# A change to a kernel

A Trainium2 kernel in Tile for eight cores. Each change is traced through the code before it is run; then its result is given, and at the end why.

## The inputs

From the reference program:

~~~python
D_MODEL = 1024
BATCH = 1
SEQ = 256
DEPTH = 2
N_BRANCH = 4
BRANCH_WIDTH = 256
SGU_HEADS = 4
SGU_HEAD_DIM = BRANCH_WIDTH // SGU_HEADS
SGU_CHUNK = 128
CONV_WIDTH = 3
POOL_WINDOWS = (2, 4, 8, 16)
POOL_GROUPS = len(POOL_WINDOWS)
POOL_GROUP_DIM = BRANCH_WIDTH // POOL_GROUPS
GLA_HEADS = 4
GLA_DK = 32
GLA_DV = BRANCH_WIDTH // GLA_HEADS
GLA_RANK = 16
GLA_TAU = 16.0
GLA_CHUNK = 64
D_FF = 2816
N_EXPERTS = 8
TOP_K = 2
EPS = 1e-6
A_COLS = 2 * BRANCH_WIDTH
B_COLS = 3 * BRANCH_WIDTH
C_COLS = BRANCH_WIDTH
D_COLS = 2 * GLA_HEADS * GLA_DK + 2 * GLA_HEADS * GLA_DV + GLA_RANK
G_COLS = N_BRANCH * D_MODEL
IN_COLS = A_COLS + B_COLS + C_COLS + D_COLS + G_COLS
SPLITS = (A_COLS, A_COLS + B_COLS, A_COLS + B_COLS + C_COLS, A_COLS + B_COLS + C_COLS + D_COLS)
N_DENSE = (DEPTH + 1) // 2
N_MOE = DEPTH // 2
kernel_name = "hybrid_gated_multimixer_moe_trunk"
~~~

The reference program's inputs, by name, type and shape, before any split over the cores:

~~~text
x: bfloat16 [1, 256, 1024]
norm_mix: bfloat16 [2, 1024]
w_in: bfloat16 [2, 1024, 6416]
b_gate: bfloat16 [2, 4, 1024]
sgu_w: bfloat16 [2, 4, 128, 128]
sgu_b: bfloat16 [2, 4, 128]
sgu_norm: bfloat16 [2, 256]
conv_w: bfloat16 [2, 3, 256]
conv_b: bfloat16 [2, 256]
pool_w: bfloat16 [2, 4, 64, 64]
pool_scale: bfloat16 [2, 256]
gla_wg2: bfloat16 [2, 16, 128]
gla_bg: bfloat16 [2, 128]
gla_norm: bfloat16 [2, 64]
branch_proj: bfloat16 [2, 4, 256, 1024]
w_out: bfloat16 [2, 1024, 1024]
norm_ffn: bfloat16 [2, 1024]
ffn_w1: bfloat16 [1, 1024, 2816]
ffn_w3: bfloat16 [1, 1024, 2816]
ffn_w2: bfloat16 [1, 2816, 1024]
moe_router: bfloat16 [1, 1024, 8]
moe_w1: bfloat16 [1, 8, 1024, 2816]
moe_w3: bfloat16 [1, 8, 1024, 2816]
moe_w2: bfloat16 [1, 8, 2816, 1024]
final_norm: bfloat16 [1024]
~~~

## The kernel

This version passes the check below. Parts that the changes do not touch are left out, as marked.

~~~python
import ml_dtypes
import numpy as np
import concourse.bass as bass
from concourse import mybir
BF = mybir.dt.bfloat16
HF = mybir.dt.float16
F32 = mybir.dt.float32
ACT = mybir.ActivationFunctionType
OP = mybir.AluOpType
AX = mybir.AxisListType
GROUPS = [list(range(8))]
EPS = 1e-6
SH = ("core_a", "core_b", "hbm")
S, D, F = 256, 1024, 2816
FL = F // 8
CAP = 128
A0, B0, C0, D0, G0 = 0, 512, 1280, 1536, 2320
ET = mybir.EngineType
def input_shard_spec():
    return {
        "norm_ffn": (None, SH),
        "final_norm": (SH,),
        "b_gate": (None, None, SH),
        "conv_w": (None, None, SH),
        "conv_b": (None, SH),
        "pool_scale": (None, SH),
        "sgu_norm": (None, SH),
        "branch_proj": (None, None, None, SH),
        "w_out": (None, None, SH),
        "ffn_w1": (None, None, SH),
        "ffn_w3": (None, None, SH),
        "ffn_w2": (None, SH, None),
        "moe_w1": (None, SH, None, None),
        "moe_w3": (None, SH, None, None),
        "moe_w2": (None, SH, None, None),
    }
def _tables():
    p = np.arange(128)[:, None]
    f = np.arange(128)[None, :]
    ident = (p == f).astype(np.float32)
    ones = np.ones((128, 128), np.float32)
    upper = (p <= f).astype(np.float32)
    iota = np.broadcast_to(np.arange(256)[None, :], (128, 256))
    const = np.concatenate([ident, ones, upper, iota], axis=1)
    band = np.zeros((8, 128, 2, 256), np.float32)
    for r in range(8):
        w = 2 << (r // 2)
        m = np.zeros((256, 256), np.float64)
        for a in range(256):
            n = min(a + 1, w)
            m[a - n + 1 : a + 1, a] = 1.0 / n
            m[a, a] -= 1.0
        band[r] = m.reshape(2, 128, 256).transpose(1, 0, 2)
    return const.astype(np.float16), band.astype(np.float16)
def kernel(tc, ins, outs):
    nc = tc.nc
    with tc.manual_schedule(engines={ET.SP, ET.PE, ET.Activation, ET.DVE, ET.Pool}):
        _kernel(tc, nc, ins, outs[0])
def _kernel(tc, nc, ins, out):
    const_np, band_np = _tables()
    const_d = nc.inline_tensor(const_np, name="const_tab")
    band_d = nc.inline_tensor(band_np, name="band_tab")
    sp, act, pe, dve, pool_e = nc.sync, nc.scalar, nc.tensor, nc.vector, nc.gpsimd
    def dep(a, b, sync=False):
        cls = mybir.DependencyClass.Sync if sync else mybir.DependencyClass.NoSync
        tc.add_manual_dep(a.ins, b.ins.name, mybir.DependencyInfo(cls, mybir.DependencyReason.DATA), reason="order")
    pid_s = sp.partition_id()
    pid_g = pool_e.partition_id()
    def flip(q):
        return q + 1 - (q % 2) * 2
    import contextlib
    with contextlib.ExitStack() as st:
        cpool = st.enter_context(tc.sbuf_pool(name="cpool", bufs=1))
        wpool = st.enter_context(tc.sbuf_pool(name="wpool", bufs=1))
        apool = st.enter_context(tc.sbuf_pool(name="apool", bufs=1))
        tpool = st.enter_context(tc.sbuf_pool(name="tpool", bufs=1))
        tf = st.enter_context(tc.sbuf_pool(name="tf", bufs=12))
        tb = st.enter_context(tc.sbuf_pool(name="tb", bufs=7))
        psum = st.enter_context(tc.psum_pool(name="psum", bufs=8))
        def ps(name, dtype=F32):
            return psum.tile([128, 512 if dtype == F32 else 1024], dtype, name=name, tag="ps")
        def tft(name):
            return tf.tile([128, S], F32, name=name, tag="tf")
        stream = []
        def wdma(out_, in_, window=3):
            d = sp.dma_start(out=out_, in_=in_)
            if window and len(stream) >= window:
                dep(d, stream[-window], sync=True)
            stream.append(d)
            return d
        def load_branch_w(l, window):
            w = ins["w_in"][l].rearrange("(k p) n -> p k n", p=128)
            wb = wpool.tile([128, 8, 448], BF, name=f"wb{l}", tag="wb")
            pool_e.memset(wb[:, :, 144:160], 0.0)
            def ld(a, z, src, n=None):
                wdma(wb[:, :, a:z], w[:, :, src if n is None else bass.ds(src, n)], window)
            h, own, oth = pid_s // 2, pid_s * 32, flip(pid_s) * 32
            ld(128, 144, slice(D0 + 768, D0 + 784))
# ... lines 99 to 111 left out
        def make_rep(l):
            rep = wpool.tile([128, 2, 8, 4, 32], BF, name=f"rep{l}", tag="rep")
            for j in range(2):
                src = wb[l][:, :, 192 + 32 * j : 224 + 32 * j].unsqueeze(2).broadcast_to([128, 8, 4, 32])
                (pool_e if l == 0 and j else dve).tensor_copy(rep[:, j], src)
            return rep
        def load_gate_w(l, window):
            w = ins["w_in"][l].rearrange("(k p) n -> p k n", p=128)
            wg = wpool.tile([128, 4, 8, 128], BF, name=f"wg{l}", tag="wg")
            for i in range(4):
                for j in range(2):
                    load_small(1)
                    wdma(
                        wg[:, i, 4 * j : 4 * j + 4], w[:, 4 * j : 4 * j + 4, bass.ds(pid_s * 128 + (G0 + i * D), 128)], window
                    )
            return wg
        def load_proj_w(l, window):
            wp = wpool.tile([128, 8, 128], BF, name=f"wp{l}", tag="wp")
            for i in range(4):
                wdma(wp[32 * i : 32 * i + 32], ins["branch_proj"][l, i].rearrange("(r c) n -> c r n", c=32), window)
            return wp
        def load_out_w(l, window):
            wo = wpool.tile([128, 8, 128], BF, name=f"wo{l}", tag="wo")
            v_ = ins["w_out"][l].rearrange("(k p) n -> p k n", p=128)
            for j in range(2):
                wdma(wo[:, 4 * j : 4 * j + 4], v_[:, 4 * j : 4 * j + 4], window)
            return wo
        x_tok = apool.tile([128, 2, D], BF, name="x_tok", tag="big1")
        const = cpool.tile([128, const_np.shape[1]], HF, name="const")
        sp.dma_start(out=const[:], in_=const_d[:, :])
        for n in range(2):
            sp.dma_start(out=x_tok[:, n], in_=ins["x"][0, n * 128 : n * 128 + 128])
        ident = const[:, 0:128]
        ones = const[:, 128:256]
        upper = const[:, 256:384]
        onup = const[:, 128:384].rearrange("p (a t) -> p a t", a=2)
        iota = const[:, 384:640]
        mh = cpool.tile([128, 2], F32, name="mh")
        dve.memset(mh[:], -0.5)
        warm = cpool.tile([128, 1], F32, name="warm")
        dve.memset(warm[:], 0.0)
        zer = cpool.tile([128, S], F32, name="zer")
        dve.memset(zer[:], 0.0)
        rown = cpool.tile([8, 128], BF, name="rown")
        act.dma_start(out=rown[:], in_=ins["norm_mix"][0].rearrange("(k p) -> k p", p=128))
        rowa = cpool.tile([10, 128], BF, name="rowa")
        rowb = cpool.tile([12, 128], BF, name="rowb")
        rowc = cpool.tile([5, 128], BF, name="rowc")
        wb, wg, wp, wo = [None, None], [None, None], [None, None], [None, None]
        wg2 = cpool.tile([16, 2, 32], BF, name="wg2")
        band = cpool.tile([128, 2, 256], HF, name="band")
        sgw = cpool.tile([128, 2, 128], BF, name="sgw")
        sgb = cpool.tile([1, 2, 128], BF, name="sgb")
        sgn = cpool.tile([128, 2, 32], BF, name="sgn")
        pw = cpool.tile([64, 2, 32], BF, name="pw")
        rt = cpool.tile([128, 8], BF, name="rt")
        oh8 = cpool.tile([128, 8], HF, name="oh8")
        x_own = apool.tile([128, 2, 128], BF, name="x_own")
        wg2r = cpool.tile([16, 2, 4, 32], BF, name="wg2r")
        cx = cpool.tile([128, S + 2], HF, name="cx")
        cs = cpool.tile([128, 2], F32, name="cs")
        halfc = cpool.tile([128, 2, 32], BF, name="halfc")
        ident32 = cpool.tile([128, 128], F32, name="ident32")
        ones32 = cpool.tile([128, 128], F32, name="ones32")
        gq = pool_e
        h2 = pid_g // 2
        with nc.allow_non_contiguous_dma(reason="small parameter loads"):
            gq.dma_start(out=wg2[:], in_=ins["gla_wg2"][:, :, bass.ds(h2 * 32, 32)].rearrange("l r c -> r l c"))
            for l in range(2):
# ... lines 181 to 190 left out
        wb[0] = load_branch_w(0, None)
        pool_e.tensor_copy(ident32[:], ident)
        pool_e.tensor_copy(wg2r[:], wg2[:].unsqueeze(2).broadcast_to([16, 2, 4, 32]))
        with nc.allow_non_contiguous_dma(reason="small parameter loads"):
            gq.dma_start(out=rowb[2:8, 32:64], in_=ins["conv_w"].rearrange("l i c -> (l i) c"))
            gq.dma_start(out=rowb[0:2, 32:64], in_=ins["conv_b"][:, :])
# ... lines 197 to 217 left out
        def load_small(n):
            with nc.allow_non_contiguous_dma(reason="small parameter loads"):
                for _ in range(min(n, len(small))):
                    o_, i_ = small.pop(0)
                    sp.dma_start(out=o_, in_=i_)
        sp.dma_start(out=x_own[:], in_=ins["x"][0][:, bass.ds(pid_s * 128, 128)].rearrange("(n p) d -> p n d", p=128))
        wg[0] = load_gate_w(0, 4)
        load_small(100)
        wp[0] = load_proj_w(0, 4)
        zdum = zer[:].bitcast(HF)
        def keep_warm(n):
            p = ps("pdum")
            for _ in range(n):
                pe.matmul(p[:, 0:512], zdum[:, 0:128], zdum[:, 0:512], start=True, stop=True)
        act.activation(warm[:], warm[:], ACT.Softplus)
        keep_warm(8)
        identb = cpool.tile([128, 128], BF, name="identb")
        dve.tensor_copy(identb[:], ident)
        pta = ps("pta", BF)
        pe.transpose(pta[:, 0:8], rown[:], identb[0:8, 0:8])
        g0f = cpool.tile([128, 8], F32, name="g0f")
        dve.tensor_copy(g0f[:], pta[:, 0:8])
        ss0 = cpool.tile([128, 2], F32, name="ss0")
        junk = apool.tile([128, D], BF, name="junk", tag="junk")
        act.activation(junk[:], x_tok[:, 0], ACT.Square, accum_out=ss0[:, 0:1])
        act.activation(junk[:], x_tok[:, 1], ACT.Square, accum_out=ss0[:, 1:2])
        hT = apool.tile([128, 8, S], HF, name="hT0", tag="xa")
        pts = [ps(f"pt{kk}", BF) for kk in range(2)]
# ... lines 246 to 249 left out
        for k in range(8):
            a = (k % 4) * 256
            if k >= 6:
                act.activation(hT[:, k], pts[k // 4][:, a : a + 256], ACT.Copy, scale=g0f[:, k : k + 1])
            else:
                dve.tensor_scalar(hT[:, k], pts[k // 4][:, a : a + 256], g0f[:, k : k + 1], None, OP.mult)
        def make_r(name, ss):
            r = tpool.tile([128, 6], F32, name=f"r_{name}", tag="r4")
            dve.tensor_scalar(r[:, 0:2], ss, 1.0 / D, EPS, OP.mult, OP.add)
            dve.tensor_scalar(r[:, 4:6], ss, EPS / D, EPS * EPS, OP.mult, OP.add)
            pool_e.tensor_tensor(r[:, 0:2], r[:, 0:2], mh[:], OP.pow)
            dg = tft(f"dg_{name}")
            for n in range(2):
                dve.tensor_scalar(dg[:, n * 128 : n * 128 + 128], ident32[:], r[:, n : n + 1], None, OP.mult)
            dve.tensor_tensor(r[:, 2:4], r[:, 0:2], r[:, 0:2], OP.mult)
            return r, dg
        def make_rb(name, dg):
            p = ps(f"prb_{name}")
            pe.matmul(p[:, 0:S], ones32[:], dg[:], start=True, stop=True)
            rb = tpool.tile([128, S], F32, name=f"rb_{name}", tag="rb")
            act.copy(rb[:], p[:, 0:S])
            return rb
        def allgather(name, src, f, tag=None, dtype=HF):
            ev = apool.tile([128, 8, f], dtype, name=name, tag=tag or name)
            with tc.collective(replica_groups=GROUPS, shared_outs=[ev[:]], sems=1) as cc:
                inc = cc.remote_dma_broadcast_einops(ev[:], src, remote_sem=cc.sems[0], repeat="R p f -> S p R f")
                cc.wait_inc(cc.sems[0], inc, acquire=[ev[:]])
            return ev
        def alltoall(name, part):
            ev = apool.tile([128, 8, S], HF, name=name, tag="ya")
            with tc.collective(replica_groups=GROUPS, shared_outs=[ev[:]], sems=1) as cc:
                inc = cc.remote_dma_broadcast_einops(
                    ev[:].rearrange("p r f -> p (r f)"),
                    part[:].rearrange("p r f -> p (r f)"),
                    remote_sem=cc.sems[0],
                    rearrange="R p (S f) -> S p (R f)",
                )
                cc.wait_inc(cc.sems[0], inc, acquire=[ev[:]])
            return ev
        spin = cpool.tile([128, 1], F32, name="spin")
        def norm_exchange(name, gcol, route=False):
            xg = tb.tile([128, S], HF, name=f"xg_{name}", tag="tb")
            dve.tensor_scalar(xg[:], xres[:], pf[:, gcol : gcol + 1], None, OP.mult)
            sq = tb.tile([128, S], BF, name=f"sq_{name}", tag="tb")
            act.activation(sq[:], xres[:], ACT.Square)
            w_ = 9 if route else 1
            p1 = ps(f"pss_{name}")
            p1v = p1[:, 0 : 2 * w_].rearrange("p (n e) -> p n e", n=2)
            if route:
                ptt = ps("pxt", HF)
                for n in range(2):
                    pe.matmul(p1v[:, n, 1:9], xg[:, n * 128 : n * 128 + 128], rt[:], start=True, stop=True)
                for n in range(2):
                    pe.transpose(ptt[:, n * 128 : n * 128 + 128], xg[:, n * 128 : n * 128 + 128], ident)
                xg = tpool.tile([128, 2, 128], HF, name="xtk")
                dve.tensor_copy(xg[:], ptt[:, 0:256].rearrange("p (n f) -> p n f", n=2))
            for n in range(2):
                pe.matmul(p1v[:, n, 0:1], sq[:, n * 128 : n * 128 + 128], ones[:, 0:1], start=True, stop=True)
            if not route:
                keep_warm(8)
            ss1 = tpool.tile([128, 2, w_], F32, name=f"ss1_{name}", tag="ss1")
            dve.tensor_copy(ss1[:], p1v)
            ssa = apool.tile([128, 8, 2, w_], F32, name=f"ssa_{name}", tag="ssa")
            if route:
                xa = apool.tile([128, 2, 8, 128], HF, name="xta", tag="big1")
            else:
                xa = apool.tile([128, 8, S], HF, name=f"xa_{name}", tag="xa")
            with tc.collective(replica_groups=GROUPS, shared_outs=[xa[:], ssa[:]], sems=2) as cc:
                def send_x():
                    pat = "R p n f -> S p n R f" if route else "R p f -> S p R f"
                    return cc.remote_dma_broadcast_einops(xa[:], xg[:], remote_sem=cc.sems[0], repeat=pat)
                def send_s():
                    return cc.remote_dma_broadcast_einops(ssa[:], ss1[:], remote_sem=cc.sems[1], repeat="R p n f -> S p R n f")
                if route:
# ... lines 324 to 327 left out
                    cc.wait_inc(cc.sems[0], i0, acquire=[xa[:]])
                else:
                    i0 = send_x()
                    i1 = send_s()
# ... lines 332 to 334 left out
            ss = tpool.tile([128, 2, w_], F32, name=f"ss_{name}", tag="ss")
            dve.tensor_reduce(ss[:], ssa[:].rearrange("p r n e -> p n e r"), AX.X, OP.add)
            if route:
                return xa, ss
            r, dg = make_r(name, ss[:, :, 0])
            return xa, r, dg
        scT = cpool.tile([128, 2, S], HF, name="scT")
# ... lines 342 to 344 left out
        def prep_bias():
            ptb = ps("ptb", BF)
            pe.transpose(ptb[:, 0:10], rowa[:], identb[0:10, 0:10])
            hbs = cpool.tile([128, 10], F32, name="hbs")
            dve.tensor_scalar(hbs[:, 0:2], ptb[:, 0:2], -1.0, None, OP.mult)
            dve.tensor_scalar(hbs[:, 2:10], ptb[:, 2:10], 0.5, None, OP.mult)
            return hbs
        pf = cpool.tile([128, 17], F32, name="pf")
        def prep_branch():
# ... lines 354 to 358 left out
            cd = cpool.tile([128, 6, 32], BF, name="cdiag")
# ... lines 360 to 365 left out
            t = cpool.tile([128, 2, 128], BF, name="sgwT")
            dve.tensor_tensor(
                t[:],
                ptb[:, 128:384].rearrange("p (l c) -> p l c", l=2),
                upper.unsqueeze(1).broadcast_to([128, 2, 128]),
                OP.mult,
            )
# ... lines 373 to 375 left out
        def prep_gains():
            ptb = ps("ptd", BF)
            pe.transpose(ptb[:, 0:5], rowc[:], identb[0:5, 0:5])
            dve.tensor_copy(pf[:, 12:17], ptb[:, 0:5])
        hbs = xres = None
        def mixer(l, hT, r, dg):
# ... lines 382 to 384 left out
            def tgroup(name, lhs, m):
                p = ps(name)
                for k in range(8):
                    pe.matmul(p[0:m, 0:S], lhs(k), hT[:, k], start=(k == 0), stop=(k == 7))
                return p
            def rep(j):
                return lambda k: b_rep[:, j, k].rearrange("p a c -> p (a c)")
            y = apool.tile([128, S], HF, name=f"y{l}", tag="y")
            sg = apool.tile([128, 4, S], HF, name=f"sg{l}", tag="sg")
# ... lines 394 to 398 left out
            glr = tpool.tile([16, S], HF, name=f"glr{l}", tag="glr")
# ... lines 400 to 402 left out
            pg = ps(f"pg{l}")
            pe.matmul(pg[:, 0:S], wg2r[:, l].rearrange("p a c -> p (a c)"), glr[:], start=True, stop=True)
            spl = tft(f"spl{l}")
            act.activation(spl[:], pg[:, 0:S], ACT.Softplus, scale=-1.0, bias=hbs[:, l : l + 1])
# ... lines 407 to 409 left out
            for n in range(2):
                for k in range(8):
                    pe.matmul(
                        pvv[:, n], hT[:, k, n * 128 : n * 128 + 128], b[:, k, 256:448], start=(k == 0), stop=(k == 7)
                    )
            pq = tgroup(f"pq{l}", rep(1), 128)
            cum = tft(f"cum{l}")
            dve.tensor_tensor_scan(cum[:], spl[:], zer[:], 0.0, OP.add, OP.add)
            for n in range(1, 4):
                dve.tensor_scalar(cs[32 * n : 32 * n + 32, 0:1], cum[32 * n : 32 * n + 32, 64 * n - 1 : 64 * n], -1.0 / 16, None, OP.mult)
            dve.tensor_scalar(cs[:, 1:2], cs[:, 0:1], -1.0, None, OP.mult)
            vz = tpool.tile([128, 2, 128], HF, name=f"vz{l}", tag="vz")
# ... lines 422 to 428 left out
            vq = tpool.tile([128, 2, 64], F32, name=f"vq{l}", tag="vq")
# ... lines 430 to 432 left out
            if l == 0:
                pool_e.tensor_tensor(sgn[:], sgn[:], halfc[:], OP.mult)
            dve.scalar_tensor_tensor(vq[:], vq[:], C_GG, v, OP.add, OP.mult)
            act.activation(vq[:], vq[:], ACT.Tanh, scale=C_G2 / 2)
            qdec = tft(f"qdec{l}")
            dve.scalar_tensor_tensor(qdec[:], pq[:, 0:S], 32.0**-0.5, e2[:], OP.mult, OP.mult)
            p1 = tgroup(f"p1_{l}", lambda k: b[:, k, 0:128], 128)
            gv = tpool.tile([128, 2, 64], HF, name=f"gv{l}", tag="gv")
            for n in range(2):
                act.activation(gv[:, n], pvv[:, n, 128:192], ACT.Copy, scale=r[:, 2 + n : 3 + n])
            v2 = tpool.tile([128, 2, 64], F32, name=f"v2{l}", tag="v2")
            dve.scalar_tensor_tensor(v2[:], vq[:], 1.0, v, OP.add, OP.mult)
            if l == 0:
                prep_branch()
            p1s = tft(f"p1s{l}")
            dve.tensor_tensor(p1s[:], p1[:, 0:S], rb[:], OP.mult)
            nv = tpool.tile([128, 2], F32, name=f"nv{l}", tag="nv")
            nrm = tpool.tile([128, 2], F32, name=f"nrm{l}", tag="nrm")
            jk = tpool.tile([128, 64], F32, name=f"jk{l}", tag="jk")
# ... lines 452 to 455 left out
            def gate_mm(i):
                return tgroup(f"pgate{l}_{i}", lambda k: g[:, i, k], 128)
            def gate_ev(i, p):
                gs = tft(f"gs{l}_{i}")
                dve.tensor_tensor(gs[:], p[:, 0:S], rb[:], OP.mult)
                c = 2 + 4 * l + i
                act.activation(sg[:, i], gs[:], ACT.Tanh, scale=0.5, bias=hbs[:, c : c + 1])
            pcs = []
            for n in range(4):
                pc = ps(f"pc{l}_{n}")
                pcs.append(pc)
                for s_ in range(n // 2 + 1):
                    m_ = 64 if n % 2 == 0 and s_ == n // 2 else 128
                    pe.matmul(
                        pc[0:m_, s_ * 64 : s_ * 64 + 64],
                        khat[32 * n : 32 * n + 32, s_ * 128 : s_ * 128 + m_],
                        qdec[32 * n : 32 * n + 32, 64 * n : 64 * n + 64],
                        start=True,
                        stop=True,
                        tile_position=(32 * n, 0),
                    )
            dve.tensor_tensor(scT[0:64, 0, 0:64], pcs[0][0:64, 0:64], upper[0:64, 0:64], OP.mult)
            dve.tensor_tensor(scT[:, 0, 64:128], pcs[1][:, 0:64], upper[:, 64:128], OP.mult)
            act.copy(scT[:, 0, 128:192], pcs[2][:, 0:64])
            dve.tensor_tensor(
                scT[:, :, 192:256], pcs[3][:, 0:128].rearrange("p (a t) -> p a t", a=2), onup[:, :, 64:128], OP.mult
            )
            dve.tensor_tensor(scT[0:64, 1, 128:192], pcs[2][0:64, 64:128], upper[0:64, 0:64], OP.mult)
            dve.tensor_tensor(cx[32:64, 2 : S + 2], p1s[32:64], p4s[32:64], OP.mult)
            dve.tensor_scalar(nv[:], nv[:], 1.0 / 256, EPS, OP.mult, OP.add)
            pool_e.tensor_tensor(nv[:], nv[:], mh[:], OP.pow)
            th = tft(f"th{l}")
            act.activation(th[:], p1s[:], ACT.Tanh, scale=0.5)
            pg0 = gate_mm(0)
            po = ps(f"po{l}")
            pe.matmul(po[:, 0:64], scT[:, 0, 0:128], gv[:, 0], start=True, stop=True)
            pe.matmul(po[:, 64:128], scT[:, 0, 128:256], gv[:, 0], start=True, stop=False)
            pe.matmul(po[:, 64:128], scT[:, 1, 128:256], gv[:, 1], start=False, stop=True)
            for n in range(2):
                act.activation(jk[:], po[:, n * 64 : n * 64 + 64], ACT.Square, accum_out=nrm[:, n : n + 1])
            dve.scalar_tensor_tensor(uq[0:32], uq[0:32], C_GG, p1s[0:32], OP.add, OP.mult)
            dve.scalar_tensor_tensor(nrm[:], nrm[:], 1.0 / 64, r[:, 4:6], OP.mult, OP.add)
            pool_e.tensor_tensor(nrm[:], nrm[:], mh[:], OP.pow)
            act.activation(th[0:32], uq[0:32], ACT.Tanh, scale=C_G2 / 2)
# ... lines 500 to 507 left out
            pl = tpool.tile([64, S], HF, name=f"pl{l}", tag="pl")
            act.copy(pl[:], pp[0:64, 0:S])
            vn = tpool.tile([128, 2, 32], HF, name=f"vn{l}", tag="vn")
            for n in range(2):
                dve.scalar_tensor_tensor(vn[:, n], v2[:, n, 0:32], nv[:, n : n + 1], sgn[:, l], OP.mult, OP.mult)
            dve.scalar_tensor_tensor(y[32:64], pcv[32:64, 0:S], pf[32:64, l : l + 1], p1s[64:96], OP.add, OP.mult)
            pm = ps(f"pm{l}")
            for n in range(2):
                pe.matmul(pm[0:32, n * 128 : n * 128 + 128], vn[:, n], sgwT[l], start=True, stop=False)
                pe.matmul(pm[0:32, n * 128 : n * 128 + 128], ones[0:1, 0:32], sgb[:, l], start=False, stop=True)
            ur = tft(f"ur{l}")
            dve.scalar_tensor_tensor(ur[:], th[:], 1.0, p1s[:], OP.add, OP.mult)
            on = tpool.tile([128, 2, 32], HF, name=f"on{l}", tag="on")
            for n in range(2):
                dve.tensor_scalar(on[:, n], po[:, n * 64 : n * 64 + 32], nrm[:, n : n + 1], None, OP.mult)
            pp2 = ps(f"pp2{l}")
            pe.matmul(pp2[64:96, 0:S], pw[:, l], pl[:], start=True, stop=True, tile_position=(0, 64))
            act.activation(y[64:96], pp2[64:96, 0:S], ACT.Copy, scale=pf[64:96, 8 + l : 9 + l])
            po2 = ps(f"po2{l}")
            for n in range(2):
                pe.matmul(po2[96:128, n * 128 : n * 128 + 128], on[:, n], ident, start=True, stop=True, tile_position=(0, 96))
            dve.tensor_scalar(ur[96:128], ur[96:128], pf[96:128, 10 + l : 11 + l], 0.5, OP.mult, OP.mult)
            dve.scalar_tensor_tensor(y[0:32], pm[0:32, 0:S], UFAC, ur[0:32], OP.mult, OP.mult)
# ... lines 531 to 534 left out
            for i in range(2, 4):
                dve.tensor_scalar(sg[:, i], sg[:, i], 1.0, None, OP.add)
            if l == 0:
                xres = apool.tile([128, S], F32, name="xres")
                pt = ps("ptx", BF)
                for n in range(2):
                    pe.transpose(pt[:, n * 128 : n * 128 + 128], x_own[:, n], identb[:])
                act.copy(xres[:], pt[:, 0:256])
                prep_gains()
            keep_warm(2)
# ... lines 545 to 556 left out
            mm = [tb.tile([128, S], HF, name=f"m{l}_{i}", tag="tb") for i in range(4)]
            for i in range(2, 4):
                act.copy(mm[i][:], pj[i][:, 0:S])
            for i in range(2):
                dve.scalar_tensor_tensor(mm[i][:], sg[:, i], 1.0, pj[i][:, 0:S], OP.add, OP.mult)
            for i in range(2, 4):
                dve.tensor_tensor(mm[i][:], mm[i][:], sg[:, i], OP.mult)
            dve.tensor_tensor(mm[0][:], mm[0][:], mm[1][:], OP.add)
            dve.tensor_tensor(mm[2][:], mm[2][:], mm[3][:], OP.add)
            mg = tb.tile([128, S], HF, name=f"mg{l}", tag="tb")
            dve.tensor_tensor(mg[:], mm[0][:], mm[2][:], OP.add)
            keep_warm(8)
            ma = allgather(f"ma{l}", mg[:], S, tag="ma")
            pw_ = ps(f"pwo{l}")
            for rr in range(8):
                pe.matmul(pw_[:, 0:S], wo[l][:, rr], ma[:, rr], start=(rr == 0), stop=(rr == 7))
            dve.scalar_tensor_tensor(xres[:], pw_[:, 0:S], 0.5, xres[:], OP.mult, OP.add)
        UFAC = 0.5
        w1 = wpool.tile([128, 8, FL], BF, name="w1", tag="fw1")
        w3 = wpool.tile([128, 8, FL], BF, name="w3", tag="fw3")
# ... lines 577 to 583 left out
        w2r = wpool.tile([128, 3, D], BF, name="w2r", tag="fw2")
# ... lines 585 to 587 left out
        def fload(n):
            for _ in range(min(n, len(fq))):
                wdma(*fq.pop(0))
        mw1 = wpool.tile([128, 8, F], BF, name="mw1")
        mw3 = wpool.tile([128, 8, F], BF, name="mw3")
# ... lines 593 to 596 left out
        for hf in range(2):
            for j in range(8):
                a, z = hf * 1408, hf * 1408 + 1408
                mlist.append((mw1[:, j, a:z], m1v[:, j, a:z]))
                mlist.append((mw3[:, j, a:z], m3v[:, j, a:z]))
        def mload(n):
            for _ in range(min(n, len(mlist))):
                wdma(*mlist.pop(0))
        reps = [make_rep(0), None]
# ... lines 606 to 613 left out
        def ffn_mm(i, j, m):
            w = (w1, w3)[j]
            p = ps(f"pf{i}{j}")
            for k in range(8):
                pe.matmul(p[0:m, 0:S], w[:, k, i * 128 : i * 128 + m], xa[:, k], start=(k == 0), stop=(k == 7))
            return p
        def ffn_act(i, m, pa, pb_):
            ar = tft(f"ar{i}")
            dve.tensor_tensor(ar[0:m], pa[0:m, 0:S], rb[0:m], OP.mult)
            th = tft(f"fth{i}")
            act.activation(th[0:m], ar[0:m], ACT.Tanh, scale=0.5)
            br = tft(f"br{i}")
            dve.scalar_tensor_tensor(br[0:m], pb_[0:m, 0:S], 0.5, rb[0:m], OP.mult, OP.mult)
            dve.scalar_tensor_tensor(ar[0:m], th[0:m], 1.0, ar[0:m], OP.add, OP.mult)
            av = tb.tile([128, S], HF, name=f"av{i}", tag="tb")
            dve.tensor_tensor(av[0:m], ar[0:m], br[0:m], OP.mult)
            return av
        def ffn_out(i, m, av):
            for d in range(8):
                pe.matmul(
                    pfs[d // 2][:, (d % 2) * 256 : (d % 2) * 256 + 256],
                    w2r[0:m, i, d * 128 : d * 128 + 128],
                    av[0:m],
                    start=(i == 0 and d % 2 == 0),
                    stop=(i == 2 and d % 2 == 1),
                )
# ... lines 640 to 652 left out
        fpart = apool.tile([128, 8, S], HF, name="fpart", tag="big2")
        for q in range(4):
            o_ = fpart[:, 2 * q : 2 * q + 2]
            i_ = pfs[q][:, 0:512].rearrange("p (a t) -> p a t", a=2)
            if q % 2 == 0:
                act.copy(o_, i_)
            else:
                dve.tensor_copy(o_, i_)
        wg[1] = load_gate_w(1, 3)
        wp[1] = load_proj_w(1, 3)
        wo[1] = load_out_w(1, 3)
        fin = alltoall("fin", fpart)
        act.activation(warm[:], warm[:], ACT.Softplus)
        keep_warm(8)
        po = ps("pffn")
        for rr in range(8):
            pe.matmul(po[:, 0:S], ident, fin[:, rr], start=(rr == 0), stop=(rr == 7))
        dve.tensor_tensor(xres[:], xres[:], po[:, 0:S], OP.add)
        xa, r, dg = norm_exchange("m1", 13)
        mload(100)
        mixer(1, xa, r, dg)
        xta, lgs = norm_exchange("f1", 15, route=True)
        mw2 = []
        for i, t in enumerate(("mw2_0", "mw2_1", "fw1", "fw3", "fw2", "wb", "rep", "wg")):
            a, z = (i * 3, min(22, i * 3 + 3)) if t != "rep" else (18, 20)
            if t == "wg":
                a, z = 20, 22
            t = wpool.tile([128, z - a, D], BF, name=f"mw2_{i}", tag=t)
            for q in range(z - a):
                wdma(t[:, q], m2v[:, a + q])
                mw2.append(t[:, q])
        rs = tpool.tile([128, 2], F32, name="rs")
        dve.tensor_scalar(rs[:], lgs[:, :, 0], 1.0 / D, EPS, OP.mult, OP.add)
        pool_e.tensor_tensor(rs[:], rs[:], mh[:], OP.pow)
        lg = lgs[:, :, 1:9]
        lgm = tpool.tile([128, 2, 8], F32, name="lgm")
        dve.tensor_tensor(lgm[:], lg, oh8[:].unsqueeze(1).broadcast_to([128, 2, 8]), OP.mult)
        own = tpool.tile([128, 2], F32, name="own")
        dve.tensor_reduce(own[:], lgm[:], AX.X, OP.add)
        top = tpool.tile([128, 2, 8], F32, name="top")
        wk = tpool.tile([128, 2, 8], F32, name="wk")
        cmb = tpool.tile([128, 2], F32, name="cmb")
        msk = tpool.tile([128, 2], F32, name="msk")
        mskb = tpool.tile([128, 2], HF, name="mskb")
        for n in range(2):
            dve.max(top[:, n], lg[:, n, 0:8])
        dve.tensor_tensor(msk[:], own[:], top[:, :, 1], OP.is_ge)
        dve.tensor_copy(mskb[:], msk[:])
        dve.tensor_tensor(wk[:, :, 0], own[:], top[:, :, 0], OP.subtract)
        dve.tensor_tensor(wk[:, :, 1], top[:, :, 1], top[:, :, 0], OP.subtract)
        for n in range(2):
            dve.tensor_scalar(wk[:, n, 0:2], wk[:, n, 0:2], rs[:, n : n + 1], None, OP.mult)
        act.activation(wk[:, :, 2:4], wk[:, :, 0:2], ACT.Exp)
        dve.tensor_scalar(wk[:, :, 4], wk[:, :, 3], 1.0, None, OP.add)
        dve.reciprocal(wk[:, :, 4], wk[:, :, 4])
        dve.tensor_tensor(cmb[:], wk[:, :, 2], wk[:, :, 4], OP.mult)
        dve.tensor_tensor(cmb[:], cmb[:], msk[:], OP.mult)
        pos_p = ps("ppos")
        pe.matmul(pos_p[:, 0:1], upper, mskb[:, 0:1], start=True, stop=True)
        pe.matmul(pos_p[:, 1:2], ones, mskb[:, 0:1], start=True, stop=False)
        pe.matmul(pos_p[:, 1:2], upper, mskb[:, 1:2], start=False, stop=True)
        pos = tpool.tile([128, 2], F32, name="pos")
        dve.tensor_scalar(pos[:], pos_p[:, 0:2], -1.0, None, OP.add)
        sr = tpool.tile([128, 2, CAP], HF, name="sr")
        sc = tpool.tile([128, 2, CAP], HF, name="sc")
        rm = tpool.tile([128, 2], F32, name="rm")
        dve.tensor_tensor(rm[:], rs[:, 0:2], msk[:], OP.mult)
        for n in range(2):
            dve.tensor_scalar(sr[:, n], iota[:, 0:CAP], pos[:, n : n + 1], rm[:, n : n + 1], OP.is_equal, OP.mult)
            dve.tensor_scalar(sc[:, n], iota[:, 0:CAP], pos[:, n : n + 1], cmb[:, n : n + 1], OP.is_equal, OP.mult)
        he = apool.tile([128, 8, CAP], HF, name="he", tag="junk")
        xtf = xta[:].rearrange("p n r f -> p n (r f)")
        for k4 in range(2):
            pge = ps(f"pge{k4}")
            for a in range(4):
                k = k4 * 4 + a
                for n in range(2):
                    pe.matmul(
                        pge[:, a * 128 : a * 128 + 128],
                        xtf[:, n, k * 128 : k * 128 + 128],
                        sr[:, n],
                        start=(n == 0),
                        stop=(n == 1),
                    )
            o_ = he[:, k4 * 4 : k4 * 4 + 4]
            i_ = pge[:, 0:512].rearrange("p (a c) -> p a c", a=4)
            if k4 == 0:
                dve.tensor_copy(o_, i_)
            else:
                act.copy(o_, i_)
        pct = ps("pct", HF)
        for n in range(2):
            pe.transpose(pct[0:CAP, n * 128 : n * 128 + 128], sc[:, n], ident)
        cT = tpool.tile([CAP, S], HF, name="cT")
        dve.tensor_scalar(cT[:], pct[0:CAP, 0:S], 0.5, None, OP.mult)
        ae0 = apool.tile([128, 16, CAP], HF, name="ae0", tag="hT")
        ae1 = apool.tile([128, 6, CAP], HF, name="ae1")
        ae = [ae0[:, i] if i < 16 else ae1[:, i - 16] for i in range(22)]
        for i in range(22):
            pa = ps(f"pea{i}")
            for k in range(8):
                pe.matmul(pa[:, 0:CAP], mw1[:, k, i * 128 : i * 128 + 128], he[:, k], start=(k == 0), stop=(k == 7))
            pb_ = ps(f"peb{i}")
            for k in range(8):
                pe.matmul(pb_[:, 0:CAP], mw3[:, k, i * 128 : i * 128 + 128], he[:, k], start=(k == 0), stop=(k == 7))
            sl = tpool.tile([128, CAP], F32, name=f"esl{i}", tag=f"esl{i % 2}")
            act.activation(sl[:], pa[:, 0:CAP], ACT.Tanh, scale=0.5)
            dve.scalar_tensor_tensor(sl[:], sl[:], 1.0, pa[:, 0:CAP], OP.add, OP.mult)
            dve.tensor_tensor(ae[i], sl[:], pb_[:, 0:CAP], OP.mult)
        ye = apool.tile([CAP, D], HF, name="ye", tag="sg")
        py = [ps("py0"), ps("py1")]
        for i, j in [(i, j) for i in range(14) for j in range(2)] + [(i, j) for j in range(2) for i in range(14, 22)]:
            pe.matmul(py[j][0:CAP, 0:512], ae[i], mw2[i][:, j * 512 : j * 512 + 512], start=(i == 0), stop=(i == 21))
        dve.tensor_copy(ye[:, 0:512], py[0][0:CAP, 0:512])
        act.copy(ye[:, 512:1024], py[1][0:CAP, 0:512])
        part = apool.tile([128, 8, S], HF, name="part", tag="big2")
        for m2 in range(4):
            pq = ps(f"psc{m2}")
            for a in range(2):
                m = m2 * 2 + a
                pe.matmul(pq[:, a * 256 : a * 256 + 256], ye[:, m * 128 : m * 128 + 128], cT[:], start=True, stop=True)
            o_ = part[:, m2 * 2 : m2 * 2 + 2]
            i_ = pq[:, 0:512].rearrange("p (a t) -> p a t", a=2)
            if m2 % 2 == 0:
                dve.tensor_copy(o_, i_)
            else:
                act.copy(o_, i_)
        pr_all = alltoall("pr_all", part)
        keep_warm(8)
        pf_ = ps("pfin")
        for r in range(8):
            pe.matmul(pf_[:, 0:S], ident, pr_all[:, r], start=(r == 0), stop=(r == 7))
        dve.tensor_tensor(xres[:], xres[:], pf_[:, 0:S], OP.add)
        xg = tb.tile([128, S], HF, name="xgf", tag="tb")
        dve.tensor_scalar(xg[:], xres[:], pf[:, 16:17], None, OP.mult)
        sq = tb.tile([128, S], BF, name="sqf", tag="tb")
        act.activation(sq[:], xres[:], ACT.Square)
        ptx = ps("ptf", HF)
        for n in range(2):
            pe.transpose(ptx[:, n * 128 : n * 128 + 128], xg[:, n * 128 : n * 128 + 128], ident)
        pss = ps("pssf")
        for n in range(2):
            pe.matmul(pss[:, n : n + 1], sq[:, n * 128 : n * 128 + 128], ones[:, 0:1], start=True, stop=True)
        pay = tpool.tile([128, 130], F32, name="pay")
        dve.tensor_copy(pay[:, 0:128].bitcast(HF), ptx[:, 0:256])
        act.copy(pay[:, 128:130], pss[:, 0:2])
        pa_all = allgather("pa_all", pay[:], 130, tag="ma", dtype=F32)
        ssf = tpool.tile([128, 2], F32, name="ssf")
        dve.tensor_reduce(ssf[:], pa_all[:, :, 128:130].rearrange("p r n -> p n r"), AX.X, OP.add)
        rf = tpool.tile([128, 2], F32, name="rf")
        dve.tensor_scalar(rf[:], ssf[:], 1.0 / D, EPS, OP.mult, OP.add)
        pool_e.tensor_tensor(rf[:], rf[:], mh[:], OP.pow)
        ot = apool.tile([128, 2, 8, 128], BF, name="ot", tag="big1")
        dve.tensor_scalar(ot[:, 0], pa_all[:, :, 0:64].bitcast(HF), rf[:, 0:1], None, OP.mult)
        act.activation(ot[:, 1, 0:4], pa_all[:, 0:4, 64:128].bitcast(HF), ACT.Copy, scale=rf[:, 1:2])
        dve.tensor_scalar(ot[:, 1, 4:8], pa_all[:, 4:8, 64:128].bitcast(HF), rf[:, 1:2], None, OP.mult)
        for n in range(2):
            (sp if n == 0 else act).dma_start(
                out=out[0, n * 128 : n * 128 + 128, :], in_=ot[:, n].rearrange("p r f -> p (r f)")
            )
~~~

## The check

Each version is built for the chip and then run in the instruction-level simulator with its race detector on. The run must end, and the outputs must be finite and agree with the reference within bounds. A version can fail by a data race, a semaphore race, a deadlock, NaN or inf, wrong values, a read of memory that it has not written, or a refusal by the build. The simulator fills memory that was never written with NaN and refuses most reads of bytes that still belong to an earlier tile. Tile gives a tile its slot at its first write; tiles of one tag take their slots in the order in which the code first writes them, while other ready work may be reordered; a deadlock over slots is found when the kernel is built.

## Change 1, to the kernel above

~~~diff
--- before.py
+++ after.py
@@ -16,6 +16,7 @@
 CAP = 128
 A0, B0, C0, D0, G0 = 0, 512, 1280, 1536, 2320
 ET = mybir.EngineType
+I32 = mybir.dt.int32
 def input_shard_spec():
     return {
         "norm_ffn": (None, SH),
@@ -698,6 +699,50 @@
             dve.max(top[:, n], lg[:, n, 0:8])
         dve.tensor_tensor(msk[:], own[:], top[:, :, 1], OP.is_ge)
         dve.tensor_copy(mskb[:], msk[:])
+        pos_p = ps("ppos")
+        pe.matmul(pos_p[:, 2:3], ones, mskb[:, 0:1], start=True, stop=False)
+        pe.matmul(pos_p[:, 2:3], ones, mskb[:, 1:2], start=False, stop=True)
+        pe.matmul(pos_p[:, 0:1], upper, mskb[:, 0:1], start=True, stop=True)
+        pe.matmul(pos_p[:, 1:2], ones, mskb[:, 0:1], start=True, stop=False)
+        pe.matmul(pos_p[:, 1:2], upper, mskb[:, 1:2], start=False, stop=True)
+        pos = tpool.tile([128, 2], F32, name="pos")
+        dve.tensor_scalar(pos[:], pos_p[:, 0:2], -1.0, None, OP.add)
+        cnt = tpool.tile([128, 2], I32, name="cnt")
+        dve.tensor_scalar(cnt[:, 0:1], pos_p[:, 2:3], 1.0, float(CAP), OP.max, OP.min)
+        dve.tensor_copy(cnt[:, 1:2], pos_p[:, 2:3])
+        sr = tpool.tile([128, 2, CAP], HF, name="sr")
+        sc = tpool.tile([128, 2, CAP], HF, name="sc")
+        rm = tpool.tile([128, 2], F32, name="rm")
+        dve.tensor_tensor(rm[:], rs[:, 0:2], msk[:], OP.mult)
+        def one_hot(out_, p_, w_):
+            for n in range(2):
+                dve.tensor_scalar(out_[:, n], iota[:, 0:CAP], p_[:, n : n + 1], w_[:, n : n + 1], OP.is_equal, OP.mult)
+        one_hot(sr, pos, rm)
+        ncol = pe.value_load(cnt[0:1, 0:1], min_val=1, max_val=CAP)
+        shape = pe.shape_register(0)
+        pe.move_shape([shape], [[(1, ncol)]])
+        he = apool.tile([128, 8, CAP], BF, name="he", tag="junk")
+        xtf = xta[:].rearrange("p n r f -> p n (r f)")
+        def gather(sel):
+            for k4 in range(4):
+                pge = ps("pge")
+                for a in range(2):
+                    k = k4 * 2 + a
+                    for n in range(2):
+                        pe.matmul(
+                            pge[:, a * CAP : a * CAP + CAP],
+                            xtf[:, n, k * 128 : k * 128 + 128],
+                            sel[:, n],
+                            start=(n == 0),
+                            stop=(n == 1),
+                        )
+                o_ = he[:, k4 * 2 : k4 * 2 + 2]
+                i_ = pge[:, 0 : 2 * CAP].rearrange("p (a c) -> p a c", a=2)
+                if k4 % 2 == 0:
+                    dve.tensor_copy(o_, i_)
+                else:
+                    act.copy(o_, i_)
+        gather(sr)
         dve.tensor_tensor(wk[:, :, 0], own[:], top[:, :, 0], OP.subtract)
         dve.tensor_tensor(wk[:, :, 1], top[:, :, 1], top[:, :, 0], OP.subtract)
         for n in range(2):
@@ -707,76 +752,72 @@
         dve.reciprocal(wk[:, :, 4], wk[:, :, 4])
         dve.tensor_tensor(cmb[:], wk[:, :, 2], wk[:, :, 4], OP.mult)
         dve.tensor_tensor(cmb[:], cmb[:], msk[:], OP.mult)
-        pos_p = ps("ppos")
-        pe.matmul(pos_p[:, 0:1], upper, mskb[:, 0:1], start=True, stop=True)
-        pe.matmul(pos_p[:, 1:2], ones, mskb[:, 0:1], start=True, stop=False)
-        pe.matmul(pos_p[:, 1:2], upper, mskb[:, 1:2], start=False, stop=True)
-        pos = tpool.tile([128, 2], F32, name="pos")
-        dve.tensor_scalar(pos[:], pos_p[:, 0:2], -1.0, None, OP.add)
-        sr = tpool.tile([128, 2, CAP], HF, name="sr")
-        sc = tpool.tile([128, 2, CAP], HF, name="sc")
-        rm = tpool.tile([128, 2], F32, name="rm")
-        dve.tensor_tensor(rm[:], rs[:, 0:2], msk[:], OP.mult)
-        for n in range(2):
-            dve.tensor_scalar(sr[:, n], iota[:, 0:CAP], pos[:, n : n + 1], rm[:, n : n + 1], OP.is_equal, OP.mult)
-            dve.tensor_scalar(sc[:, n], iota[:, 0:CAP], pos[:, n : n + 1], cmb[:, n : n + 1], OP.is_equal, OP.mult)
-        he = apool.tile([128, 8, CAP], HF, name="he", tag="junk")
-        xtf = xta[:].rearrange("p n r f -> p n (r f)")
-        for k4 in range(2):
-            pge = ps(f"pge{k4}")
-            for a in range(4):
-                k = k4 * 4 + a
-                for n in range(2):
-                    pe.matmul(
-                        pge[:, a * 128 : a * 128 + 128],
-                        xtf[:, n, k * 128 : k * 128 + 128],
-                        sr[:, n],
-                        start=(n == 0),
-                        stop=(n == 1),
-                    )
-            o_ = he[:, k4 * 4 : k4 * 4 + 4]
-            i_ = pge[:, 0:512].rearrange("p (a c) -> p a c", a=4)
-            if k4 == 0:
-                dve.tensor_copy(o_, i_)
-            else:
-                act.copy(o_, i_)
-        pct = ps("pct", HF)
-        for n in range(2):
-            pe.transpose(pct[0:CAP, n * 128 : n * 128 + 128], sc[:, n], ident)
+        one_hot(sc, pos, cmb)
         cT = tpool.tile([CAP, S], HF, name="cT")
-        dve.tensor_scalar(cT[:], pct[0:CAP, 0:S], 0.5, None, OP.mult)
+        def combine_matrix():
+            pct = ps("pct", HF)
+            for n in range(2):
+                pe.transpose(pct[0:CAP, n * 128 : n * 128 + 128], sc[:, n], ident)
+            dve.tensor_scalar(cT[:], pct[0:CAP, 0:S], 0.5, None, OP.mult)
         ae0 = apool.tile([128, 16, CAP], HF, name="ae0", tag="hT")
         ae1 = apool.tile([128, 6, CAP], HF, name="ae1")
         ae = [ae0[:, i] if i < 16 else ae1[:, i - 16] for i in range(22)]
-        for i in range(22):
-            pa = ps(f"pea{i}")
-            for k in range(8):
-                pe.matmul(pa[:, 0:CAP], mw1[:, k, i * 128 : i * 128 + 128], he[:, k], start=(k == 0), stop=(k == 7))
-            pb_ = ps(f"peb{i}")
-            for k in range(8):
-                pe.matmul(pb_[:, 0:CAP], mw3[:, k, i * 128 : i * 128 + 128], he[:, k], start=(k == 0), stop=(k == 7))
+        ye = apool.tile([CAP, D], HF, name="ye", tag="sg")
+        part = apool.tile([128, 8, S], HF, name="part", tag="big2")
+        def hidden(i, counted):
+            def mm(p, w):
+                for k in range(8):
+                    o_, i_ = p[:, 0:CAP], he[:, k]
+                    if counted:
+                        o_, i_ = o_.shape_from_register(shape), i_.shape_from_register(shape)
+                    pe.matmul(o_, w[:, k, i * 128 : i * 128 + 128], i_, start=(k == 0), stop=(k == 7))
+            pa, pb_ = banks[2 * (i % 3)], banks[2 * (i % 3) + 1]
+            mm(pa, mw1)
+            mm(pb_, mw3)
             sl = tpool.tile([128, CAP], F32, name=f"esl{i}", tag=f"esl{i % 2}")
             act.activation(sl[:], pa[:, 0:CAP], ACT.Tanh, scale=0.5)
             dve.scalar_tensor_tensor(sl[:], sl[:], 1.0, pa[:, 0:CAP], OP.add, OP.mult)
             dve.tensor_tensor(ae[i], sl[:], pb_[:, 0:CAP], OP.mult)
-        ye = apool.tile([CAP, D], HF, name="ye", tag="sg")
-        py = [ps("py0"), ps("py1")]
-        for i, j in [(i, j) for i in range(14) for j in range(2)] + [(i, j) for j in range(2) for i in range(14, 22)]:
-            pe.matmul(py[j][0:CAP, 0:512], ae[i], mw2[i][:, j * 512 : j * 512 + 512], start=(i == 0), stop=(i == 21))
-        dve.tensor_copy(ye[:, 0:512], py[0][0:CAP, 0:512])
-        act.copy(ye[:, 512:1024], py[1][0:CAP, 0:512])
-        part = apool.tile([128, 8, S], HF, name="part", tag="big2")
-        for m2 in range(4):
-            pq = ps(f"psc{m2}")
-            for a in range(2):
-                m = m2 * 2 + a
-                pe.matmul(pq[:, a * 256 : a * 256 + 256], ye[:, m * 128 : m * 128 + 128], cT[:], start=True, stop=True)
-            o_ = part[:, m2 * 2 : m2 * 2 + 2]
-            i_ = pq[:, 0:512].rearrange("p (a t) -> p a t", a=2)
-            if m2 % 2 == 0:
-                dve.tensor_copy(o_, i_)
-            else:
-                act.copy(o_, i_)
+        def down():
+            py = [ps("py0"), ps("py1")]
+            for i, j in [(i, j) for i in range(14) for j in range(2)] + [(i, j) for j in range(2) for i in range(14, 22)]:
+                pe.matmul(py[j][0:CAP, 0:512], ae[i], mw2[i][:, j * 512 : j * 512 + 512], start=(i == 0), stop=(i == 21))
+            dve.tensor_copy(ye[:, 0:512], py[0][0:CAP, 0:512])
+            act.copy(ye[:, 512:1024], py[1][0:CAP, 0:512])
+        def scatter(more):
+            for m2 in range(4):
+                pq = ps(f"psc{m2}")
+                for a in range(2):
+                    m = m2 * 2 + a
+                    pe.matmul(pq[:, a * 256 : a * 256 + 256], ye[:, m * 128 : m * 128 + 128], cT[:], start=True, stop=True)
+                o_ = part[:, m2 * 2 : m2 * 2 + 2]
+                i_ = pq[:, 0:512].rearrange("p (a t) -> p a t", a=2)
+                if more:
+                    dve.tensor_tensor(o_, i_, o_, OP.add)
+                elif m2 % 2 == 0:
+                    dve.tensor_copy(o_, i_)
+                else:
+                    act.copy(o_, i_)
+        banks = [ps(f"pe{i}") for i in range(6)]
+        for i in range(22):
+            hidden(i, i > 2)
+            if i == 8:
+                combine_matrix()
+        down()
+        scatter(False)
+        total = nc.values_load(cnt[0:1, 1:2], min_val=0, max_val=S)
+        for q in range(1, -(-S // CAP)):
+            with tc.If(total > q * CAP):
+                dve.tensor_scalar(pos[:], pos[:], -float(CAP), None, OP.add)
+                one_hot(sr, pos, rm)
+                one_hot(sc, pos, cmb)
+                combine_matrix()
+                gather(sr)
+                banks = [ps(f"pe{i}") for i in range(6)]
+                for i in range(22):
+                    hidden(i, False)
+                down()
+                scatter(True)
         pr_all = alltoall("pr_all", part)
         keep_warm(8)
         pf_ = ps("pfin")
~~~

### Trace

1. The diff in order.
 - Header: adds `I32`.
 - Routing block: moved up. `pos_p` gains column 2; `cnt` [128,2] int32 is new in tpool. `sr`, `sc`, `rm`, `pos` keep their shapes. `one_hot` is a helper. PE gets `ncol`, `shape_register(0)` and `move_shape`.
 - Gather: `he` goes from HF to BF (same bytes, tag "junk"). There are four `pge` tiles of 256 columns instead of two of 512.
 - `sc` is built later, and `cT` is filled by `combine_matrix()` after i == 8.
 - Expert loop: six fixed PSUM tiles `banks` replace 44 fresh ones. From i = 3 the matmul columns come from `shape`.
 - `down` and `scatter` become functions.
 - Overflow: `total` is loaded, and one `tc.If` repeats the pass, adding into `part`.

2. Does the third column of `pos_p` break accumulation? The three groups run one after another: column 2 (start, stop), column 0 (one matmul), column 1 (start, stop). The Trainium skill's PSUM page says `first_mm` clears the written bits of the whole bank in the quadrants, and not the data. The start for column 0 comes after column 2's closing matmul, and the start for column 1 after column 0 is finished. No group is open when another starts, so columns 0 to 2 hold their sums.

3. `cnt` legality and bytes. `dve.tensor_scalar(cnt[:, 0:1], pos_p[:, 2:3], 1.0, float(CAP), OP.max, OP.min)` has one PSUM input and an SBUF output. `dve.tensor_copy(cnt[:, 1:2], pos_p[:, 2:3])` writes the other column. `ones` puts the whole count on every partition, so `cnt[0:1, ...]` holds it. Counts are integers up to 256, exact in fp32 and after conversion. `pe.value_load(cnt[0:1, 0:1], ...)` reads a written tile, and its range 1..128 matches the clamp. Tile orders the load after the DVE write as a tile dependency. The SBUF growth is one 8-byte tile, padded to 32 bytes.

4. Moved reads. `one_hot(sr, pos, rm)` needs `rm` = `rs` × `msk`; both are computed above it. `one_hot(sc, pos, cmb)` follows `dve.tensor_tensor(cmb[:], cmb[:], msk[:], OP.mult)`. `mskb` is copied before the first matmul. No name is read before its writer.

5. Gather run by hand. k4 = 0 handles k = 0, 1, writing columns 0:128 and 128:256, each as an n = 0 start and an n = 1 stop. k4 = 3 handles k = 6, 7. The copy reads exactly 0:256 and fills `he[:, 2*k4 : 2*k4+2]`, so all eight k are covered. PSUM is [128,512] F32, one bank. BF moving data meets BF weights. The rounding is bf16 level on normalised activations, small beside the bf16 weights.

6. Can the counted matmuls leave columns that ACT reads unwritten? `act.activation(sl[:], pa[:, 0:CAP], ...)` reads 128 columns, while i > 2 writes only `ncol`. At i = 0 the banks are 0, 1; at i = 1, 2, 3; at i = 2, 4, 5. All three are uncounted, so all six tiles get 128 columns. At i = 3 banks 0, 1 come back with, for example, 64 columns, and 64..127 still hold i = 0's data. i = 21 maps to banks 0, 1 too. The line `hidden(i, i > 2)` closes the NaN question.

7. Are the stale columns right in value? `sr` is zero for slots at or above the count, since no selected token has that `pos` and unselected ones are multiplied by `rm` = 0. Hence `he` is zero there, i = 0..2 leave exact zeros, and (tanh(0)+1)·0·0 = 0. With a count of 0 the clamp gives one column, also zero. With a count above 128 the clamp gives all 128. Each counted k = 0 matmul starts afresh and k = 1..7 add on the same columns, so the written bits agree. The values survive.

8. Shape register pattern. `[[(1, ncol)]]` is step 1, count `ncol`, applied to `p[:, 0:CAP]` and `he[:, k]`, both with unit step along the free dimension and 128 partitions. The register is set once and nothing rewrites it. Element counts of output and input therefore match on every counted matmul. The Trainium skill does not say how such an operand is bounded on TensorE; `max_val=CAP` keeps it inside the tile.

9. Bank reuse hazard: at i = 3 PE overwrites banks 0, 1 while ACT and DVE may be reading i = 0's. They are accesses to the same tiles, and Tile adds the write-after-read waits, with same-bank pairs on two engines serialized. The static access behind each register shape starts at column 0, inside the range already read. PE gets three i of slack. The removed per-i tiles' slot waits are replaced by these.

10. PSUM slots, eight of tag "ps". `pos_p` and the four `pge` tiles finish before or during the first trips. Six banks are first written in order at i = 0, 1, 2. `pct` is written after i = 8 and makes seven; its last reader is the `cT` multiply on DVE, whose inputs do not wait on later tiles. `py0` is the eighth or takes its place, `py1` the other. Six plus two is eight, with no holder waiting on `py`: the banks' last readers need only i = 21's matmuls, issued before `down`. The `psc` tiles follow once banks are released. No slot cycle.

11. `cT` timing: written after i = 8, read in `scatter(False)`. `ye` is filled by two 512-column halves. `part` gets all eight slices through m2 = 0..3. Nothing is read early, and `alltoall` still follows.

12. Overflow block. `range(1, -(-256 // 128))` is just q = 1. `total` comes from `cnt` column 1 with range 0..256, and `nc.values_load` precedes the test `total > 128`. If it is not taken, `part` from the first pass stands. If taken, `pos` drops by 128, so ranks 128..255 map to 0..127 and earlier ranks go negative and match nothing. `gather`, 22 uncounted `hidden`, `down` and `scatter(True)` rewrite tiles already owned. `dve.tensor_tensor(o_, i_, o_, OP.add)` has one PSUM and one SBUF input in identical element positions, so it is legal and in place. `banks` is rebound before `hidden` uses it, and fresh tiles get full writes first.

13. Are resources in the block still held? `xta` (tag "big1") is replaced only by `ot`, written after `pa_all`. `mw1`, `mw3`, `mw2` have no later owner. The `esl` tags of bufs = 1 recycle as outside. No DMA or collective sits inside the If, so a branch cannot change the collective count; the receive tiles come later. Even choices that differ between cores leave each core to issue one `pr_all`.

14. Weighing. No fault was met. The riskiest new access is the 128-column read of a bank that a counted matmul partly wrote, closed by `hidden(i, i > 2)` with zero columns of `he`. Residual doubt rests on the builder's handling of the register shapes and the If under manual scheduling, and on the parts of norm_exchange left out. The forecast is that the version passes.

Verdict before the run: it passes the check (chance of passing: 77 in 100).

### Result

The version passed the check.

## Why change 1 passed

A near version read memory that it had not written, or went out of bounds:

~~~text
concourse.bass_interp.WorkerFailure: Worker process crashed during simulation: 1 (exit code 1), 2 (exit code 1), 3 (exit code 1), 4 (exit code 1), 5 (exit code 1), 6 (exit code 1), 7 (exit code 1), 8 (exit code 1)
Worker 1 raised RuntimeError: Attempt to read data for psum tensor pea3_1410 (id: 100) accessed memory that's potentially conflicting with
- pge_1316 (line 82, id: 92)
(The other workers' errors are in this exception's `raised`, and on stderr.)
~~~

From that version to this one:

~~~diff
--- before.py
+++ after.py
@@ -700,6 +700,4 @@
         dve.tensor_tensor(msk[:], own[:], top[:, :, 1], OP.is_ge)
         dve.tensor_copy(mskb[:], msk[:])
-        for i in range(5):
-            pe.matmul(ps(f"pzero{i}")[:, 0:512], zdum[:, 0:128], zdum[:, 0:512], start=True, stop=True)
         pos_p = ps("ppos")
         pe.matmul(pos_p[:, 2:3], ones, mskb[:, 0:1], start=True, stop=False)
@@ -774,7 +772,6 @@
                         o_, i_ = o_.shape_from_register(shape), i_.shape_from_register(shape)
                     pe.matmul(o_, w[:, k, i * 128 : i * 128 + 128], i_, start=(k == 0), stop=(k == 7))
-            pa = ps(f"pea{i}")
+            pa, pb_ = banks[2 * (i % 3)], banks[2 * (i % 3) + 1]
             mm(pa, mw1)
-            pb_ = ps(f"peb{i}")
             mm(pb_, mw3)
             sl = tpool.tile([128, CAP], F32, name=f"esl{i}", tag=f"esl{i % 2}")
@@ -802,4 +799,5 @@
                 else:
                     act.copy(o_, i_)
+        banks = [ps(f"pe{i}") for i in range(6)]
         for i in range(22):
             hidden(i, i > 2)
@@ -816,4 +814,5 @@
                 combine_matrix()
                 gather(sr)
+                banks = [ps(f"pe{i}") for i in range(6)]
                 for i in range(22):
                     hidden(i, False)
~~~

The place that could most easily have broken is the full-width read of a bank that a counted matmul filled only in part. `mm` writes the columns named by `shape` when `counted`, but `act.activation(sl[:], pa[:, 0:CAP], ...)` and the multiplies read all 128.

Two lines keep it right. `banks = [ps(f"pe{i}") for i in range(6)]` makes six tiles that last through the loop, and `hidden(i, i > 2)` fills all six at full width for i = 0, 1, 2 (banks 0 to 5). From i = 3 the columns past `ncol` are the same tile's own earlier bytes. They are zero, because `sr` has no hit past the count, so `he` is zero there.

The near version called `ps(f"pea{i}")` for every i. Its message names `pea3`, the first counted tile, and `pge`, whose bytes still lay in that slot. Its five `pzero` matmuls wrote other tiles of the same tag, which gives the new tile no ownership of the columns; they were also followed by `ppos` and the `pge` tiles.

The deciding rule, that bytes still belonging to an earlier tile may not be read, is stated in the check and shown by the message.

On a chip. No chip run of this version is shown, and a pass in the simulator leaves that open.

The trace in hindsight. The forecast was right. Steps 6 and 7 decided it: full writes at i = 0 to 2 on tiles that persist, then zero stale columns.

Step 13 stands: the printed code gives `mw1`, `mw3` and the `mw2` tiles no later owner and puts no DMA or collective inside the If. 

Step 8 left the register-shaped operand's bounds to `max_val=CAP`; the pass settles that the builder and simulator accept it. Step 10's slot order also built. Whether any core's count exceeded 128, so that the `tc.If` arm ran, is not shown. Step 14 left norm_exchange's unprinted lines open; the change does not touch them.

To carry over. When a matmul's column count comes from a register but its readers keep the full width, check that the same PSUM tile, not merely the same slot, was fully written earlier, and that the stale columns hold values the result can bear.
